# A change to a kernel

A Trainium2 kernel in Tile for eight cores. Each change is traced through the code before it is run; then its result is given, and at the end why.

## The inputs

From the reference program:

~~~python
D_MODEL = 1024
BATCH = 1
SEQ = 512
DEPTH = 2
DEC_BATCH = 1
DEC_SEQ = 256
PAST_LEN = 128
N_META = 16
BLOCK = 128
WINDOW = 128
N_HEADS = 8
N_KV_HEADS = 2
GQA_GROUP = N_HEADS // N_KV_HEADS
HEAD_DIM = 64
Q_DIM = N_HEADS * HEAD_DIM
KV_DIM = N_KV_HEADS * HEAD_DIM
POOL_DIM = D_MODEL // 2
POOL_WINDOWS = (2, 4, 8, 16)
N_POOL_GROUPS = len(POOL_WINDOWS)
POOL_GROUP = POOL_DIM // N_POOL_GROUPS
IN_DIM = Q_DIM + 2 * KV_DIM + POOL_DIM
MIX_DIM = Q_DIM + POOL_DIM
N_FOURIER_GROUPS = 4
FOURIER_GROUP = D_MODEL // N_FOURIER_GROUPS
D_FF = 2816
N_EVEN = (DEPTH + 1) // 2
N_ODD = DEPTH // 2
EPS = 1e-6
NEG_INF = -1e30
kernel_name = "hybrid_bidir_swa_pool_fnet_encoder"
_drawn_inputs = setup_float32
def setup_float32(seed: int = 0) -> dict:
    key = jax.random.key(0)
    ks = jax.random.split(key, 20)
    f32 = jnp.float32
    def nrm(k, shape, scale):
        return jax.random.normal(k, shape, f32) * scale
    def gain(k, shape):
        return 1.0 + 0.02 * jax.random.normal(k, shape, f32)
    return {
        "x_prompt": nrm(ks[0], (BATCH, SEQ, D_MODEL), 1.0),
        "x_sample": nrm(ks[1], (DEC_BATCH, DEC_SEQ, D_MODEL), 1.0),
        "meta_tokens": nrm(ks[2], (N_META, D_MODEL), 1.0),
        "norm_ffn1": gain(ks[3], (DEPTH, D_MODEL)),
        "ffn1_w_gate": nrm(ks[4], (DEPTH, D_MODEL, D_FF), D_MODEL ** -0.5),
        "ffn1_w_up": nrm(ks[5], (DEPTH, D_MODEL, D_FF), D_MODEL ** -0.5),
        "ffn1_w_down": nrm(ks[6], (DEPTH, D_FF, D_MODEL), D_FF ** -0.5),
        "norm_mix": gain(ks[7], (DEPTH, D_MODEL)),
        "w_in_ap": nrm(ks[8], (N_EVEN, D_MODEL, IN_DIM), D_MODEL ** -0.5),
        "attn_sink": nrm(ks[9], (N_EVEN, N_HEADS), 0.5),
        "pool_w": nrm(ks[10], (N_EVEN, N_POOL_GROUPS, POOL_GROUP, POOL_GROUP), POOL_GROUP ** -0.5),
        "pool_scale": gain(ks[11], (N_EVEN, POOL_DIM)),
        "w_out_ap": nrm(ks[12], (N_EVEN, MIX_DIM, D_MODEL), MIX_DIM ** -0.5),
        "w_out_fourier": nrm(ks[13], (N_ODD, D_MODEL, D_MODEL), D_MODEL ** -0.5),
        "norm_ffn2": gain(ks[14], (DEPTH, D_MODEL)),
        "ffn2_w_gate": nrm(ks[15], (DEPTH, D_MODEL, D_FF), D_MODEL ** -0.5),
        "ffn2_w_up": nrm(ks[16], (DEPTH, D_MODEL, D_FF), D_MODEL ** -0.5),
        "ffn2_w_down": nrm(ks[17], (DEPTH, D_FF, D_MODEL), D_FF ** -0.5),
        "norm_final": gain(ks[18], (D_MODEL,)),
    }
def setup_float32(seed=0):
    import zlib
    import numpy as np
    out = dict(_drawn_inputs(seed))
    spreads = {}
    factors = {'norm_ffn1': 5.222,
     'norm_mix': 3.657,
     'attn_sink': 60.352,
     'pool_scale': 5.024,
     'norm_ffn2': 6.078,
     'norm_final': 8.391}
    for name, (base, spread) in spreads.items():
        noise = np.random.default_rng([zlib.crc32(name.encode()), seed]).standard_normal(out[name].shape)
        drawn = base * np.exp(spread * noise) if base else spread * noise
        out[name] = __import__('jax').numpy.asarray(drawn.astype(out[name].dtype))
    for name, factor in factors.items():
        out[name] = (out[name] * factor).astype(out[name].dtype)
    return out
def setup_inputs():
    return {k: jnp.asarray(v).astype(jnp.bfloat16) for k, v in setup_float32(0).items()}
~~~

## The kernel

This version passes the check below.

~~~python
import math
import ml_dtypes
import numpy as np
import concourse.bass as bass
import concourse.tile as tile
from concourse import mybir
BF = mybir.dt.bfloat16
F32 = mybir.dt.float32
I32 = mybir.dt.int32
AF = mybir.ActivationFunctionType
ALU = mybir.AluOpType
ALL = ("core_a", "core_b", "hbm")
GROUPS = [list(range(8))]
EPS = 1e-6
D = 1024
FF = 352
MT = [(0, 128), (128, 128), (256, 96)]
CH = [
    dict(name="P1", seq=0, pos=0, T=256, tiles=[(0, 128), (128, 128)]),
    dict(name="P2", seq=0, pos=256, T=272, tiles=[(0, 128), (128, 128), (256, 16)]),
    dict(name="S", seq=1, pos=0, T=272, tiles=[(0, 128), (128, 128), (256, 16)]),
]
SEQS = [528, 272]
SEQ_TILES = [[(128 * i, min(128, L - 128 * i)) for i in range((L + 127) // 128)] for L in SEQS]
def input_shard_spec():
    return {
        "ffn1_w_gate": (None, None, ALL),
        "ffn1_w_up": (None, None, ALL),
        "ffn1_w_down": (None, ALL, None),
        "ffn2_w_gate": (None, None, ALL),
        "ffn2_w_up": (None, None, ALL),
        "ffn2_w_down": (None, ALL, None),
        "norm_mix": (None, ALL),
        "norm_ffn2": (None, ALL),
        "norm_final": (ALL,),
        "attn_sink": (None, ALL),
        "w_out_ap": (None, None, ALL),
        "w_out_fourier": (None, None, ALL),
    }
def _bf(a):
    return np.ascontiguousarray(np.asarray(a, dtype=np.float64).astype(np.float32).astype(ml_dtypes.bfloat16))
def _dft(n, rows, cols, scale, fn):
    k = (np.outer(rows, cols) % n).astype(np.float64)
    return fn(2 * np.pi * k / n) * scale
def _consts():
    c = {}
    c["ident"] = _bf(np.eye(128))
    p = np.arange(128)[:, None]
    col = np.arange(384)[None, :]
    dist = np.abs(p + 128 - col)
    c["pdist"] = _bf(np.where(dist <= 128, dist.astype(np.float64), 1e36))
    c["slopes"] = np.ascontiguousarray(np.tile((2.0 ** -(np.arange(8) + 1.0))[:, None, None], (1, 128, 1)).astype(np.float32))
    fr = np.arange(256)
    cf = _dft(256, fr, fr, 1.0 / 16.0, np.cos).reshape(2, 128, 256)
    sf = _dft(256, fr, fr, 1.0 / 16.0, np.sin).reshape(2, 128, 256)
    c["dftf"] = _bf(np.stack([cf, sf]).transpose(2, 0, 1, 3))
    for s, L in enumerate(SEQS):
        nt = len(SEQ_TILES[s])
        t = np.zeros((128, nt, 2, L))
        for i, (o, n) in enumerate(SEQ_TILES[s]):
            t[:n, i, 0] = _dft(L, np.arange(o, o + n), np.arange(L), L ** -0.5, np.cos)
            t[:n, i, 1] = -_dft(L, np.arange(o, o + n), np.arange(L), L ** -0.5, np.sin)
        c["dftl%d" % s] = _bf(t)
    nt = sum(len(x) for x in SEQ_TILES)
    pb = np.zeros((8, 128, nt, 144))
    for r in range(8):
        w = (2, 4, 8, 16)[r // 2]
        j = 0
        for s, L in enumerate(SEQS):
            B = np.zeros((L, L))
            for t in range(L):
                lo, hi = max(t - w // 2, 0), min(t + w - w // 2, L)
                B[lo:hi, t] = 1.0 / (hi - lo)
                B[t, t] -= 1.0
            for o, n in SEQ_TILES[s]:
                for q in range(144):
                    t = o - 8 + q
                    if 0 <= t < L:
                        pb[r, :n, j, q] = B[o : o + n, t]
                j += 1
    c["poolb"] = _bf(pb)
    return c
def kernel(tc, ins, outs):
    nc = tc.nc
    cst = {k: nc.inline_tensor(v, name="kc_" + k) for k, v in _consts().items()}
    pools = []
    def pool(name, bufs, psum=False):
        cm = tc.psum_pool(name=name, bufs=bufs) if psum else tc.sbuf_pool(name=name, bufs=bufs)
        pools.append(cm)
        return cm.__enter__()
    P = pool("persist", 1)
    X = pool("xload", 3)
    W = pool("work", 3)
    W2 = pool("work2", 2)
    PG = pool("pg", 2, True)
    PD = pool("pd", 3, True)
    PM = pool("pm", 1, True)
    def dma(out, in_, eng=None):
        return (eng or nc.sync).dma_start(out=out, in_=in_)
    def load(name, shape, dt, src, eng=None, tag=None):
        t = P.tile(shape, dt, name=name, tag=tag, bufs=3) if tag else P.tile(shape, dt, name=name)
        dma(t[:], src, eng)
        return t
    def x_rows(ch, off, n):
        src = ins["x_prompt"] if ch["seq"] == 0 else ins["x_sample"]
        a = ch["pos"] + off
        parts = []
        if a < 16:
            parts.append((0, 16 - a, ins["meta_tokens"][a:16, :]))
            parts.append((16 - a, n - (16 - a), src[0, 0 : a + n - 16, :]))
        else:
            parts.append((0, n, src[0, a - 16 : a - 16 + n, :]))
        return parts
    xt = {}
    def load_x(ci):
        for ti, (o, n) in enumerate(CH[ci]["tiles"]):
            t = X.tile([128, D], BF, name="xt", tag="xt", bufs=8)
            for p0, pn, src in x_rows(CH[ci], o, n):
                dma(t[p0 : p0 + pn, :], src)
            xt[ci, ti] = t
    wg, wu, wd = {}, {}, {}
    def load_w(f, l, which):
        k = (f, l)
        if which == "g":
            wg[k] = load("wg%d%d" % k, [128, 8, FF], BF, ins["ffn%d_w_gate" % f][l].rearrange("(k p) f -> p k f", p=128), tag="wg")
        elif which == "u":
            wu[k] = load("wu%d%d" % k, [128, 8, FF], BF, ins["ffn%d_w_up" % f][l].rearrange("(k p) f -> p k f", p=128), tag="wu")
        else:
            t = P.tile([128, 3, D], BF, name="wd%d%d" % k, tag="wd", bufs=3)
            src = ins["ffn%d_w_down" % f][l]
            dma(t[:, 0:2, :], src[0:256, :].rearrange("(k p) f -> p k f", p=128))
            dma(t[0:96, 2, :], src[256:352, :])
            wd[k] = t
    ident = P.tile([128, 128], BF, name="ident")
    grow = P.tile([8, 128], BF, name="grow")
    growb = P.tile([9, 128], BF, name="growb")
    gcol = P.tile([128, 17], F32, name="gcol")
    grow1 = P.tile([1, 128], BF, name="grow1")
    gcol1 = P.tile([128, 1], F32, name="gcol1")
    tiny = P.tile([1, 2], F32, name="tiny")
    G_MIX, G_F2, G_FIN, G_PS = [8, 9], [10, 11], 12, 13
    load_x(2)
    dma(ident[:], cst["ident"][:, :], nc.scalar)
    dma(grow[:], ins["norm_ffn1"][0].rearrange("(k p) -> k p", p=128), nc.scalar)
    nc.vector.memset(tiny[:], 0.0)
    nc.scalar.activation(tiny[:, 1:2], tiny[:, 0:1], AF.Silu)
    load_w(1, 0, "g")
    load_w(1, 0, "u")
    load_x(1)
    load_w(1, 0, "d")
    load_x(0)
    nc.gpsimd.dma_start(out=growb[0:2, :], in_=ins["norm_mix"][:, :])
    nc.gpsimd.dma_start(out=growb[2:4, :], in_=ins["norm_ffn2"][:, :])
    nc.gpsimd.dma_start(out=growb[4:5, :], in_=ins["norm_final"][:].rearrange("(o p) -> o p", o=1))
    nc.gpsimd.dma_start(out=growb[5:9, :], in_=ins["pool_scale"][0].rearrange("(g p) -> g p", p=128))
    pid_s = nc.sync.partition_id()
    pid_p = nc.tensor.partition_id()
    zeros = P.tile([128, 512], BF, name="zeros")
    nc.vector.memset(zeros[:], 0.0)
    ones = P.tile([128, 1], BF, name="ones")
    nc.vector.memset(ones[:], 1.0)
    hb = [P.tile([128, 8, c["T"] + 4], BF, name="hb" + c["name"]) for c in CH]
    own = [P.tile([128, c["T"] + 4], BF, name="own" + c["name"]) for c in CH]
    send = [P.tile([128, 8, c["T"]], BF, name="send" + c["name"]) for c in CH]
    recv = [P.tile([128, 8, c["T"]], BF, name="recv" + c["name"]) for c in CH]
    h = [P.tile([128, c["T"]], F32, name="h" + c["name"]) for c in CH]
    rbc = [None] * 3
    rtok = [None] * 3
    bg = []
    owner = []
    vt = [P.tile([128, 3], F32, name="v" + c["name"]) for c in CH]
    def drip(n=1):
        for _ in range(min(n, len(bg))):
            bg.pop(0)()
    def flush():
        drip(len(bg))
        del owner[:]
    def merge(old):
        new = bg[:]
        del bg[:]
        while old or new:
            if old:
                bg.append(old.pop(0))
            if new:
                bg.append(new.pop(0))
    def newton(v, r):
        d = {}
        def t(k, dt=F32):
            d[k] = W2.tile([128, 3], dt, name="n" + k, tag="n" + k)
            return d[k]
        def half_step(last):
            def f1():
                y = d["y"]
                nc.vector.tensor_tensor(t("a")[:], y[:], y[:], op=ALU.mult)
            def f2():
                nc.vector.scalar_tensor_tensor(t("b")[:], in0=d["a"][:], scalar=-0.5, in1=v[:], op0=ALU.mult, op1=ALU.mult)
            def f3():
                y = d["y"]
                o = r if last else t("z")
                nc.vector.scalar_tensor_tensor(o[:], in0=d["b"][:], scalar=1.5, in1=y[:], op0=ALU.add, op1=ALU.mult)
                d["y"] = o
            return [f1, f2, f3]
        def g1():
            nc.vector.tensor_single_scalar(t("s", I32)[:], v[:].bitcast(I32), 1, op=ALU.logical_shift_right)
        def g2():
            nc.vector.tensor_scalar(t("y")[:].bitcast(I32), d["s"][:], -1.0, float(0x5F3759DF), op0=ALU.mult, op1=ALU.add)
        return [g1, g2] + half_step(False) + half_step(True)
    def finish_stats(ci):
        owner.append(ci)
        r = W.tile([128, 3], F32, name="rt", tag="rt%d" % ci, bufs=2)
        rh = W.tile([128, 3], BF, name="rh", tag="rh%d" % ci, bufs=2)
        rl = W.tile([128, 3], BF, name="rl", tag="rl%d" % ci, bufs=2)
        rtok[ci] = (r, rh, rl)
        bg.extend(newton(vt[ci], r))
        bg.append(lambda: nc.vector.tensor_copy(rh[:], r[:]))
        bg.append(lambda: nc.vector.tensor_tensor(rl[:], r[:], rh[:], op=ALU.subtract))
    def seed_stats(ci, src):
        bg.append(lambda: nc.vector.tensor_scalar(vt[ci][:], src[:], 1.0 / D, EPS, op0=ALU.mult, op1=ALU.add))
    def prep_gains():
        ps = PM.tile([128, 16], BF, name="psg0", tag="pm")
        nc.tensor.transpose(ps[:, :8], grow[:], ident[:8, :8])
        nc.vector.tensor_copy(gcol[:, :8], ps[:, :8])
    def prep_gains2():
        ps = PM.tile([128, 16], BF, name="psg1", tag="pm")
        nc.tensor.transpose(ps[:, :9], growb[:], ident[:9, :9])
        nc.vector.tensor_copy(gcol[:, 8:17], ps[:, :9])
    sst = [P.tile([128, 3], F32, name="ss" + c["name"]) for c in CH]
    for t in sst:
        nc.vector.memset(t[:], 0.0)
    def pro_square(ci, ti):
        n = CH[ci]["tiles"][ti][1]
        x = xt[ci, ti]
        junk = W2.tile([128, D], BF, name="junk", tag="junk")
        if ci == 2 and ti == 1:
            nc.vector.tensor_tensor_reduce(junk[:n, :], x[:n, :], x[:n, :], 1.0, 0.0, ALU.mult, ALU.add, sst[ci][:n, ti : ti + 1])
        else:
            nc.scalar.activation(junk[:n, :], x[:n, :], AF.Square, accum_out=sst[ci][:n, ti : ti + 1])
    def pro_stats(ci):
        seed_stats(ci, sst[ci])
        finish_stats(ci)
    def pro_transpose(ci, spare=False):
        ch = CH[ci]
        for ti, (o, n) in enumerate(ch["tiles"]):
            x = xt[ci, ti]
            if spare:
                ps = PG.tile([128, 8, 128], BF, name="pst", tag="gu"[ti % 2])
            else:
                ps = PD.tile([128, 8, 128], BF, name="pst", tag="pd")
            for k in range(8):
                nc.tensor.transpose(ps[:, k, :n], x[:n, 128 * k : 128 * k + 128], ident[:n, :n])
            if (ci, ti) != (2, 1):
                nc.vector.tensor_tensor(hb[ci][:, :, o : o + n], ps[:, :, :n], gcol[:, 0:8].unsqueeze(2).broadcast_to([128, 8, n]), op=ALU.mult)
            else:
                for k in range(8):
                    nc.scalar.activation(hb[ci][:, k, o : o + n], ps[:, k, :n], AF.Copy, scale=gcol[:, k : k + 1])
    def pro_resid(ci):
        ch = CH[ci]
        ps2 = PM.tile([128, 512], BF, name="pst2", tag="pm")
        for ti, (o, n) in enumerate(ch["tiles"]):
            nc.tensor.transpose(ps2[:, o : o + n], xt[ci, ti][:n, bass.ds(pid_p * 128, 128)], ident[:n, :n])
        nc.scalar.copy(h[ci][:], ps2[:, : ch["T"]])
    def exchange_rs(ci):
        with tc.collective(replica_groups=GROUPS, shared_outs=[recv[ci][:]], sems=1, stream="c%d" % ci) as cc:
            inc = cc.remote_dma_broadcast_einops(recv[ci][:], send[ci][:], remote_sem=cc.sems[0], rearrange="R p S f -> S p R f")
            cc.wait_inc(cc.sems[0], inc, acquire=[recv[ci][:]])
    def exchange_ag(ci):
        with tc.collective(replica_groups=GROUPS, shared_outs=[hb[ci][:]], sems=1, stream="c%d" % ci) as cc:
            inc = cc.remote_dma_broadcast_einops(hb[ci][:], own[ci][:], remote_sem=cc.sems[0], repeat="R p f -> S p R f")
            cc.wait_inc(cc.sems[0], inc, acquire=[hb[ci][:]])
    relieve = [False]
    def publish1(ci, gain):
        T = CH[ci]["T"]
        sq = W.tile([128, 272], BF, name="sq", tag="sq")
        nc.scalar.activation(sq[:, :T], h[ci][:], AF.Square)
        if relieve[0]:
            nc.scalar.activation(own[ci][:, :T], h[ci][:], AF.Copy, scale=gain)
        else:
            nc.vector.tensor_scalar(own[ci][:, :T], h[ci][:], gain, None, op0=ALU.mult)
        return sq
    def token_sums(tl, sq, dst):
        ps = PM.tile([128, 4], F32, name="pss", tag="pm")
        nt = len(tl)
        full = sum(1 for _, n in tl if n == 128)
        for i, (o, n) in enumerate(tl):
            nc.tensor.matmul(ps[:n, i : i + 1], sq[:, o : o + n], ones[:], start=True, stop=True)
        cp = nc.scalar.copy if relieve[0] else nc.vector.tensor_copy
        cp(dst[:, 0:full], ps[:, :full])
        if full < nt:
            n = tl[-1][1]
            cp(dst[:n, full:nt], ps[:n, full:nt])
    def publish2(ci, sq):
        T = CH[ci]["T"]
        token_sums(CH[ci]["tiles"], sq, own[ci][:, T : T + 4])
        exchange_ag(ci)
    def norm_stats(ci, mix=False):
        T = CH[ci]["T"]
        old = []
        if mix:
            old = bg[:]
            del bg[:]
        else:
            flush()
        sv = W.tile([128, 3], F32, name="nsv", tag="nsv%d" % ci, bufs=2)
        bg.append(lambda: nc.vector.tensor_reduce(sv[:], hb[ci][:, :, T : T + 3].rearrange("p r t -> p t r"), axis=mybir.AxisListType.X, op=ALU.add))
        seed_stats(ci, sv)
        finish_stats(ci)
        merge(old)
    def norm_bc(ci):
        ch = CH[ci]
        if ci in owner:
            flush()
        _, rh, rl = rtok[ci]
        pb = PM.tile([128, 512], F32, name="prb", tag="pm")
        for i, (o, n) in enumerate(ch["tiles"]):
            for j, t in enumerate((rh, rl)):
                nc.tensor.matmul(pb[:, o : o + n], t[:n, i : i + 1].broadcast_to([n, 128]), ident[:n, :n], start=j == 0, stop=j == 1)
        b = W.tile([128, 272], F32, name="rb", tag="rb%d" % ci, bufs=1)
        nc.scalar.copy(b[:, : ch["T"]], pb[:, : ch["T"]])
        rbc[ci] = b
    scl = [0.5] * 3
    def ffn(ci, f, l, late=False, hooks={}, dve_evac=(2, 5), tanh=False):
        scl[ci] = 0.25 if tanh else 0.5
        T = CH[ci]["T"]
        key = (f, l)
        act = W2.tile([128, 3, 272], BF, name="act", tag="act")
        pgs, pus, pds, tg = {}, {}, {}, {}
        def hook(n):
            for fn in hooks.get(n, ()):
                fn()
        def gate(mi):
            m0, mn = MT[mi]
            pgs[mi] = pg = PG.tile([128, 512], F32, name="psg", tag="g")
            for k in range(8):
                nc.tensor.matmul(pg[:mn, :T], wg[key][:, k, m0 : m0 + mn], hb[ci][:, k, :T], start=k == 0, stop=k == 7)
        def up(mi):
            m0, mn = MT[mi]
            pus[mi] = pu = PG.tile([128, 512], F32, name="psu", tag="u")
            for k in range(8):
                nc.tensor.matmul(pu[:mn, :T], wu[key][:, k, m0 : m0 + mn], hb[ci][:, k, :T], start=k == 0, stop=k == 7)
        sg = {}
        def et(mi):
            m0, mn = MT[mi]
            sg[mi] = s = W.tile([128, 272], F32, name="sg", tag="sg")
            t = W.tile([128, 272], F32, name="tg", tag="tg")
            nc.vector.tensor_tensor(t[:mn, :T], pgs[mi][:mn, :T], rbc[ci][:mn, :T], op=ALU.mult)
            drip()
            if tanh:
                tg[mi] = t
                nc.scalar.activation(s[:mn, :T], t[:mn, :T], AF.Tanh, scale=0.5)
            else:
                nc.scalar.activation(s[:mn, :T], t[:mn, :T], AF.Silu)
        def eu(mi):
            m0, mn = MT[mi]
            if tanh:
                u = W.tile([128, 272], F32, name="sg2", tag="sg2")
                nc.vector.scalar_tensor_tensor(u[:mn, :T], in0=sg[mi][:mn, :T], scalar=1.0, in1=tg[mi][:mn, :T], op0=ALU.add, op1=ALU.mult)
                drip()
                sg[mi] = u
            nc.vector.tensor_tensor(act[:mn, mi, :T], pus[mi][:mn, :T], sg[mi][:mn, :T], op=ALU.mult)
            drip()
        def down(m, k0, k1):
            if k0 == 0:
                if m < 3 or m > 4:
                    pds[m] = PD.tile([128, 512], F32, name="psd", tag="pd")
                else:
                    pds[m] = PG.tile([128, 512], F32, name="psd", tag="gu"[m - 3])
            for ki in range(k0, k1):
                kn = MT[ki][1]
                nc.tensor.matmul(pds[m][:, :T], wd[key][:kn, ki, 128 * m : 128 * m + 128], act[:kn, ki, :T], start=ki == 0, stop=ki == 2)
        def evac(m):
            if m in dve_evac:
                nc.vector.tensor_copy(send[ci][:, m, :], pds[m][:, :T])
                drip()
            else:
                nc.scalar.copy(send[ci][:, m, :], pds[m][:, :T])
        gate(0)
        if not late:
            norm_bc(ci)
        hook("g0")
        up(0)
        if late:
            hook("p1")
            gate(1)
            hook("p2")
            norm_bc(ci)
            et(0)
            hook("u0")
            eu(0)
        else:
            et(0)
            hook("u0")
            eu(0)
            gate(1)
        hook("m0")
        up(1)
        et(1)
        hook("u1")
        eu(1)
        hook("m1")
        gate(2)
        et(2)
        hook("g2")
        up(2)
        eu(2)
        hook("m2")
        for m in range(5):
            down(m, 0, 2)
        for m in range(5):
            down(m, 2, 3)
            evac(m)
            hook("d%d" % m)
        for m in range(5, 8):
            down(m, 0, 3)
            evac(m)
            hook("d%d" % m)
        exchange_rs(ci)
        hook("end")
    half = {}
    def reduce_a(ci):
        T = CH[ci]["T"]
        a = W2.tile([128, 4, 272], BF, name="ra", tag="ra", bufs=1)
        nc.vector.tensor_tensor(a[:, :, :T], recv[ci][:, 0:4, :], recv[ci][:, 4:8, :], op=ALU.add)
        drip()
        b = W2.tile([128, 2, 272], BF, name="rb2", tag="rb2", bufs=1)
        nc.vector.tensor_tensor(b[:, :, :T], a[:, 0:2, :T], a[:, 2:4, :T], op=ALU.add)
        drip()
        half[ci] = b
    def reduce_b(ci, kind):
        T = CH[ci]["T"]
        b = half[ci]
        c = W2.tile([128, 272], F32, name="rc", tag="rc", bufs=1)
        nc.vector.tensor_tensor(c[:, :T], b[:, 0, :T], b[:, 1, :T], op=ALU.add)
        drip()
        if kind == "ffn":
            d = W2.tile([128, 272], F32, name="rd", tag="rd", bufs=1)
            nc.vector.scalar_tensor_tensor(d[:, :T], in0=c[:, :T], scalar=scl[ci], in1=rbc[ci][:, :T], op0=ALU.mult, op1=ALU.mult)
            drip()
            nc.vector.tensor_tensor(h[ci][:], h[ci][:], d[:, :T], op=ALU.add)
            drip()
        else:
            nc.vector.tensor_tensor(h[ci][:], h[ci][:], c[:, :T], op=ALU.add)
            drip()
    w_in = P.tile([128, 8, 256], BF, name="w_in")
    w_o = P.tile([128, 8, 128], BF, name="w_o")
    w_pg = P.tile([128, 4, 128], BF, name="w_pg")
    wpl = P.tile([128, 4, 128], BF, name="wpl")
    wplT = P.tile([128, 4, 128], BF, name="wplT")
    negd = P.tile([128, 384], BF, name="negd")
    bias = P.tile([128, 384], F32, name="abias")
    slp1 = P.tile([128, 1], F32, name="slp1")
    sinkb = P.tile([128, 1], BF, name="sinkb")
    sink = P.tile([128, 1], F32, name="sink")
    poolb = P.tile([128, 8, 144], BF, name="poolb")
    sbufs = [P.tile([128, 385], F32, name="s_%d" % i) for i in range(3)]
    def load_mixer():
        wi = ins["w_in_ap"][0]
        offs = [pid_s * 64, (pid_s // 4) * 64 + 512, (pid_s // 4) * 64 + 640, pid_s * 64 + 768]
        for q in range(4):
            dma(w_in[:, :, 64 * q : 64 * q + 64], wi[:, bass.ds(offs[q], 64)].rearrange("(k p) f -> p k f", p=128))
        wo = ins["w_out_ap"][0]
        dma(w_o[0:64, :, :], wo[0:512, :].rearrange("(r p) f -> p r f", p=64))
        dma(w_pg[:], wo[512:1024, :].rearrange("(g p) f -> p g f", p=128))
        dma(wpl[:], ins["pool_w"][0].rearrange("g c d -> c g d"))
        dma(negd[:], cst["pdist"][:, :])
        dma(slp1[:], cst["slopes"][bass.ds(pid_s, 1), :, :].rearrange("o p q -> (o p) q"))
        dma(grow1[:], ins["norm_ffn1"][1:2, bass.ds(pid_s * 128, 128)])
        dma(sinkb[:], ins["attn_sink"][0:1, 0:1].broadcast_to([128, 1]))
        dma(poolb[:], cst["poolb"][bass.ds(pid_s, 1), :, :, :].rearrange("o p t q -> (o p) t q"))
    def prep_mixer():
        pg1 = PD.tile([128, 2], BF, name="pg1", tag="pd")
        nc.tensor.transpose(pg1[:, 0:1], grow1[:], ident[:1, :1])
        nc.vector.tensor_copy(gcol1[:], pg1[:, 0:1])
        nc.vector.tensor_scalar(bias[:], negd[:], slp1[:], None, op0=ALU.mult)
        nc.vector.tensor_scalar(sink[:], sinkb[:], -1.0, None, op0=ALU.mult)
        for s in sbufs:
            nc.vector.tensor_copy(s[:, 384:385], sink[:])
        pt = PD.tile([128, 4, 128], BF, name="wplT", tag="pd")
        for g in range(4):
            nc.tensor.transpose(pt[:, g, :], wpl[:, g, :], ident[:])
        nc.vector.tensor_tensor(wplT[:], pt[:], gcol[:, G_PS : G_PS + 4].unsqueeze(2).broadcast_to([128, 4, 128]), op=ALU.mult)
    def prep_mixer2():
        for hf in range(2):
            pw = PD.tile([128, 4, 128], F32, name="pwc", tag="pd")
            for q in range(4):
                r = 4 * hf + q
                nc.tensor.matmul(pw[64:128, q, :], wplT[:, r // 2, 64 * (r % 2) : 64 * (r % 2) + 64], w_pg[:, r // 2, :], start=True, stop=True)
            nc.scalar.copy(w_o[64:128, 4 * hf : 4 * hf + 4, :], pw[64:128])
    qT = [P.tile([64, L], BF, name="qT%d" % s) for s, L in enumerate(SEQS)]
    kT = [P.tile([64, L], BF, name="kT%d" % s) for s, L in enumerate(SEQS)]
    vu = [[P.tile([128, 128], BF, name="vu%d_%d" % (s, i)) for i in range(len(SEQ_TILES[s]))] for s in range(2)]
    mixT = [P.tile([128, c["T"]], BF, name="mixT" + c["name"]) for c in CH]
    def in_proj(ci):
        ch = CH[ci]
        T, s, pos = ch["T"], ch["seq"], ch["pos"]
        st = {}
        def qk():
            st["pq"] = pq = PD.tile([128, 512], F32, name="pqk", tag="pd")
            for k in range(8):
                nc.tensor.matmul(pq[:, :T], w_in[:, k, 0:128], hb[ci][:, k, :T], start=k == 0, stop=k == 7)
        def v(i):
            o, n = ch["tiles"][i]
            st["v", i] = pv = PD.tile([128, 512], F32, name="pvu", tag="pd")
            for k in range(8):
                nc.tensor.matmul(pv[:n, :128], hb[ci][:, k, o : o + n], w_in[:, k, 128:256], start=k == 0, stop=k == 7)
        def ve(i):
            o, n = ch["tiles"][i]
            nc.scalar.activation(vu[s][(pos + o) // 128][:n, :], st["v", i][:n, :128], AF.Copy, scale=rtok[ci][0][:n, i : i + 1])
        def qke():
            pq = st["pq"]
            nc.vector.scalar_tensor_tensor(qT[s][:, pos : pos + T], in0=pq[0:64, :T], scalar=-0.125, in1=rbc[ci][0:64, :T], op0=ALU.mult, op1=ALU.mult)
            drip()
            nc.vector.tensor_tensor(kT[s][:, pos : pos + T], pq[64:128, :T], rbc[ci][64:128, :T], op=ALU.mult)
            drip()
        return qk, v, ve, qke
    class Attn:
        def __init__(self, s, i):
            self.s, self.i = s, i
            L = SEQS[s]
            self.q0, self.qn = SEQ_TILES[s][i]
            self.k0, self.k1 = max(0, self.q0 - 128), min(L, self.q0 + 256)
            self.kn = self.k1 - self.k0
            self.lo = 384 - self.kn
            self.kts = [j for j in range(len(SEQ_TILES[s])) if self.k0 <= SEQ_TILES[s][j][0] < self.k1]
        def score_pe(self):
            s, qn = self.s, self.qn
            self.ps = PG.tile([128, 512], F32, name="pqk2", tag="g")
            nc.tensor.matmul(self.ps[:qn, : self.kn], qT[s][:, self.q0 : self.q0 + qn], kT[s][:, self.k0 : self.k1], start=True, stop=True)
        def score(self, sb):
            qn, lo = self.qn, self.lo
            c0 = self.k0 - (self.q0 - 128)
            m = W.tile([128, 1], F32, name="am", tag="am")
            nc.vector.tensor_tensor_reduce(sb[:qn, lo:384], self.ps[:qn, : self.kn], bias[:qn, c0 : c0 + self.kn], 1.0, sink[:qn, :], ALU.add, ALU.min, m[:qn, :])
            drip()
            self.pe = W.tile([128, 385], BF, name="ape", tag="ape")
            self.den = W.tile([128, 1], F32, name="aden", tag="aden")
            nc.scalar.activation(self.pe[:qn, lo:385], sb[:qn, lo:385], AF.Exp, bias=m[:qn, :], scale=-1.0, accum_out=self.den[:qn, :])
        def normalize(self):
            qn, lo = self.qn, self.lo
            rec = W.tile([128, 1], F32, name="arec", tag="arec")
            nc.vector.reciprocal(rec[:qn, :], self.den[:qn, :])
            drip()
            self.pn = W.tile([128, 384], BF, name="apn", tag="apn")
            nc.vector.tensor_scalar(self.pn[:qn, lo:384], self.pe[:qn, lo:384], rec[:qn, :], None, op0=ALU.mult)
            drip()
        def flip(self):
            s, qn = self.s, self.qn
            pt = PM.tile([128, 3, 128], BF, name="apt", tag="pm")
            self.pT = W.tile([128, 3, 128], BF, name="apT", tag="apT")
            for a, j in enumerate(self.kts):
                ko, kk = SEQ_TILES[s][j]
                c = self.lo + ko - self.k0
                nc.tensor.transpose(pt[:kk, a, :qn], self.pn[:qn, c : c + kk], ident[:qn, :qn])
            nf = sum(1 for j in self.kts if SEQ_TILES[s][j][1] == 128)
            if nf:
                nc.scalar.copy(self.pT[:, :nf, :qn], pt[:, :nf, :qn])
            if nf < len(self.kts):
                kk = SEQ_TILES[s][self.kts[-1]][1]
                nc.scalar.copy(self.pT[:kk, nf, :qn], pt[:kk, nf, :qn])
        def mix(self):
            s, i, qn, q0 = self.s, self.i, self.qn, self.q0
            self.po = po = PG.tile([128, 512], F32, name="apo", tag="u")
            base = 0 if s == 0 else len(SEQ_TILES[0])
            srcs = [(i, 8, 0, qn)]
            if i > 0:
                srcs.append((i - 1, 136, 0, min(8, qn)))
            if i + 1 < len(SEQ_TILES[s]):
                srcs.append((i + 1, 0, qn - 8, 8))
            for a, (j, b0, o0, w) in enumerate(srcs):
                kk = SEQ_TILES[s][j][1]
                nc.tensor.matmul(po[64:128, o0 : o0 + w], vu[s][j][:kk, 64:128], poolb[:kk, base + j, b0 : b0 + w], start=a == 0, stop=a == len(srcs) - 1)
            for a, j in enumerate(self.kts):
                kk = SEQ_TILES[s][j][1]
                nc.tensor.matmul(po[0:64, :qn], vu[s][j][:kk, 0:64], self.pT[:kk, a, :qn], start=a == 0, stop=a == len(self.kts) - 1)
        def put(self):
            ci = 2 if self.s else (0 if self.i < 2 else 1)
            q0 = self.q0 - CH[ci]["pos"]
            nc.scalar.copy(mixT[ci][:, q0 : q0 + self.qn], self.po[:, : self.qn])
    def mix_ag(ci):
        with tc.collective(replica_groups=GROUPS, shared_outs=[recv[ci][:]], sems=1, stream="c%d" % ci) as cc:
            inc = cc.remote_dma_broadcast_einops(recv[ci][:], mixT[ci][:], remote_sem=cc.sems[0], repeat="R p f -> S p R f")
            cc.wait_inc(cc.sems[0], inc, acquire=[recv[ci][:]])
    def out_proj(ci):
        T = CH[ci]["T"]
        pf = PD.tile([128, 512], F32, name="pso", tag="pd")
        for r in range(8):
            nc.tensor.matmul(pf[:, :T], w_o[:, r, :], recv[ci][:, r, :], start=r == 0, stop=r == 7)
        nc.vector.tensor_tensor(h[ci][:], h[ci][:], pf[:, :T], op=ALU.add)
        drip()
    wf = P.tile([128, 8, 128], BF, name="wf")
    dftf = P.tile([128, 2, 2, 256], BF, name="dftf")
    dftl = [P.tile([128, len(SEQ_TILES[s]), 2, L], BF, name="dftl%d" % s) for s, L in enumerate(SEQS)]
    wcs = P.tile([128, 8, 256], BF, name="wcs")
    ftok = [[P.tile([128, 256], BF, name="ft%d_%d" % (s, i)) for i in range(len(SEQ_TILES[s]))] for s in range(2)]
    def gate_tile(t):
        v = t[:].rearrange("p a b -> p (a b)") if len(t.shape) == 3 else t[:].rearrange("p a b c -> p (a b c)")
        nc.vector.memset(v[0:1, 0:1], 0.0)
    def load_wf():
        gate_tile(wf)
        gate_tile(dftf)
        dma(wf[:], ins["w_out_fourier"][0].rearrange("(k p) f -> p k f", p=128))
        dma(dftf[:], cst["dftf"][:, :, :, :])
    def load_dft(s):
        gate_tile(dftl[s])
        dma(dftl[s][:], cst["dftl%d" % s][:, :, :, :])
    def prep_fourier(cs, m):
        wv = wf[:].rearrange("p (g k) f -> p g k f", k=2)
        ov = wcs[:].rearrange("p (g m) f -> p g m f", m=2)
        pw = PD.tile([128, 4, 128], F32, name="pwf", tag="pd")
        for k in range(2):
            nc.tensor.matmul(pw[:], dftf[:, cs, k, 128 * m : 128 * m + 128], wv[:, :, k, :], start=k == 0, stop=k == 1)
        nc.scalar.copy(ov[:, :, m, 128 * cs : 128 * cs + 128], pw[:])
    def fourier1(ci):
        ch = CH[ci]
        s, pos = ch["seq"], ch["pos"]
        flush()
        for i, (o, n) in enumerate(ch["tiles"]):
            pf = PG.tile([128, 512], F32, name="pf1", tag="g" if i % 2 else "u")
            for k in range(8):
                nc.tensor.matmul(pf[:n, :256], hb[ci][:, k, o : o + n], wcs[:, k, :], start=k == 0, stop=k == 7)
            nc.scalar.activation(ftok[s][(pos + o) // 128][:n, :], pf[:n, :256], AF.Copy, scale=rtok[ci][0][:n, i : i + 1])
    def fourier2(ci):
        ch = CH[ci]
        T, s, pos = ch["T"], ch["seq"], ch["pos"]
        pf = PD.tile([128, 512], F32, name="pf2", tag="pd")
        nt = len(SEQ_TILES[s])
        for i, (o, n) in enumerate(SEQ_TILES[s]):
            for cs in range(2):
                nc.tensor.matmul(pf[:, :T], ftok[s][i][:n, 128 * cs : 128 * cs + 128], dftl[s][:n, i, cs, pos : pos + T], start=i == 0 and cs == 0, stop=i == nt - 1 and cs == 1)
        nc.vector.tensor_tensor(h[ci][:], h[ci][:], pf[:, :T], op=ALU.add)
    fins = [[(16, 128), (144, 112)], [(0, 128), (128, 128), (256, 16)], [(16, 128), (144, 128)]]
    finw = [260, 388, 276]
    fin = [P.tile([128, w], BF, name="fin%d" % i) for i, w in enumerate(finw)]
    finall = [hb[0], P.tile([128, 8, finw[1]], BF, name="fina1"), hb[2]]
    def fin_init():
        for ci in range(3):
            nc.gpsimd.memset(fin[ci][:], 0.0)
    def fin_pub(ci, sq):
        tl = fins[ci]
        nt = len(tl)
        pt = PD.tile([128, 512], BF, name="pft", tag="pd")
        for i, (o, n) in enumerate(tl):
            nc.tensor.transpose(pt[:n, 128 * i : 128 * i + 128], own[ci][:, o : o + n], ident[:])
        full = sum(1 for _, n in tl if n == 128)
        nc.scalar.copy(fin[ci][:, : 128 * full], pt[:, : 128 * full])
        if full < nt:
            n = tl[-1][1]
            nc.scalar.copy(fin[ci][:n, 128 * full : 128 * nt], pt[:n, 128 * full : 128 * nt])
        token_sums(tl, sq, fin[ci][:, 128 * nt : 128 * nt + 4])
        with tc.collective(replica_groups=GROUPS, shared_outs=[finall[ci][:]], sems=1, stream="c%d" % ci) as cc:
            inc = cc.remote_dma_broadcast_einops(finall[ci][:], fin[ci][:], remote_sem=cc.sems[0], repeat="R p f -> S p R f")
            cc.wait_inc(cc.sems[0], inc, acquire=[finall[ci][:]])
    def fin_stats(ci, last=False):
        nt = len(fins[ci])
        r = W.tile([128, 3], F32, name="rf", tag="rf%d" % ci, bufs=1)
        sv = W.tile([128, 3], F32, name="fsv", tag="fsv%d" % ci, bufs=1)
        rtok[ci] = (r, None, None)
        flush()
        bg.append(lambda: nc.vector.tensor_reduce(sv[:, :nt], finall[ci][:, :, 128 * nt : 128 * nt + nt].rearrange("p r t -> p t r"), axis=mybir.AxisListType.X, op=ALU.add))
        if last:
            bg.append(lambda: nc.vector.tensor_scalar(vt[ci][:, :nt], sv[:, :nt], 1.0 / D, EPS, op0=ALU.mult, op1=ALU.add))
            rt = W.tile([128, 3], F32, name="frt", tag="frt%d" % ci, bufs=1)
            bg.append(lambda: nc.scalar.activation(rt[:, :nt], vt[ci][:, :nt], AF.Sqrt))
            bg.append(lambda: nc.vector.reciprocal(r[:, :nt], rt[:, :nt]))
        else:
            bg.append(lambda: nc.vector.tensor_scalar(vt[ci][:, :nt], sv[:, :nt], 1.0 / D, EPS, op0=ALU.mult, op1=ALU.add))
            bg.extend(newton(vt[ci], r))
    def fin_out(ci, engs):
        flush()
        for i, (o, n) in enumerate(fins[ci]):
            ot = X.tile([128, D], BF, name="ot", tag="xt", bufs=8)
            dst = ot[:n].rearrange("p (r f) -> p r f", r=8)
            src = finall[ci][:n, :, 128 * i : 128 * i + 128]
            sc = rtok[ci][0][:n, i : i + 1]
            if engs[i] == "v":
                nc.vector.tensor_scalar(dst, src, sc, None, op0=ALU.mult)
            elif engs[i] == "s":
                nc.scalar.activation(dst[:, 5:8], src[:, 5:8], AF.Copy, scale=sc)
                nc.vector.tensor_scalar(dst[:, 0:5], src[:, 0:5], sc, None, op0=ALU.mult)
            else:
                nc.scalar.activation(dst, src, AF.Copy, scale=sc)
            a0 = CH[ci]["pos"] + o - 16
            dma(outs[CH[ci]["seq"]][0, a0 : a0 + n, :], ot[:n])
    def pub(ci, kind, gain):
        st = {}
        def b():
            reduce_b(ci, "ffn" if kind == "fin" else kind)
        def c():
            st["sq"] = publish1(ci, gain)
        def d():
            publish2(ci, st["sq"])
        def e():
            fin_pub(ci, st["sq"])
        return (lambda: reduce_a(ci)), b, c, (e if kind == "fin" else d)
    def col(i):
        return gcol[:, i : i + 1]
    def later(f, l, q):
        def go():
            k = (f, l)
            d, t = {"g": (wg, "wg"), "u": (wu, "wu"), "d": (wd, "wd")}[q]
            w = 3 if q == "d" else 8
            tile_ = P.tile([128, w, D if q == "d" else FF], BF, name="%s%d%d" % (t, f, l), tag=t, bufs=3)
            nc.vector.memset(tile_[0:1, 0, 0:1], 0.0)
            if q == "d":
                nc.vector.memset(tile_[0:1, 2, 0:1], 0.0)
                src = ins["ffn%d_w_down" % f][l]
                dma(tile_[:, 0:2, :], src[0:256, :].rearrange("(k p) f -> p k f", p=128))
                dma(tile_[0:96, 2, :], src[256:352, :])
            else:
                src = ins["ffn%d_w_%s" % (f, "gate" if q == "g" else "up")][l]
                dma(tile_[:], src.rearrange("(k p) f -> p k f", p=128))
            d[k] = tile_
        return go
    def steady(prev, kind, gain, nxt, load=(), extra={}):
        hk = {}
        if prev is not None:
            a, b, c, d = pub(prev, kind, gain)
            hk = {"u1": [a] + list(load), "g2": [b], "m2": [c], "d1": [d]}
        if nxt is not None:
            hk["u0"] = [lambda: norm_stats(nxt)]
        for k, v in extra.items():
            hk[k] = hk.get(k, []) + v
        return hk
    def table(fn):
        nc.scalar.activation(tiny[:, 1:2], tiny[:, 0:1], fn)
    def warm(n):
        ps = PM.tile([128, 512], F32, name="pwarm", tag="pm")
        for _ in range(n):
            nc.tensor.matmul(ps[:], zeros[:, 0:128], zeros[:], start=True, stop=True)
    A = [Attn(0, i) for i in range(5)] + [Attn(1, i) for i in range(3)]
    turn = {t: k for k, t in enumerate((5, 6, 7, 4, 3, 2, 1, 0))}
    def seq(*fns):
        def go():
            for f in fns:
                f()
        return go
    def S(t):
        return lambda: A[t].score(sbufs[turn[t] % 3])
    def K(t):
        return lambda: A[t].score_pe()
    def Z(t):
        return lambda: A[t].normalize()
    def F(t):
        return lambda: A[t].flip()
    def N(t):
        return seq(A[t].normalize, A[t].flip)
    def hot(n):
        def go():
            for _ in range(n):
                ps = PD.tile([128, 512], F32, name="phot", tag="pd")
                nc.tensor.matmul(ps[:], zeros[:, 0:128], zeros[:], start=True, stop=True)
        return go
    def M(t):
        return lambda: A[t].mix()
    def U(t):
        return lambda: A[t].put()
    def NS(ci):
        return lambda: norm_stats(ci)
    def NB(ci):
        return lambda: norm_bc(ci)
    def MA(ci):
        return lambda: mix_ag(ci)
    def mixed(ci, first, gain):
        st = {}
        def c():
            st["sq"] = publish1(ci, gain)
        return (lambda: first(ci)), c, (lambda: publish2(ci, st["sq"]))
    def early(prev, kind, gain, extra={}, last="g2"):
        a, b, c, d = pub(prev, kind, gain)
        hk = {"u0": [a], "m0": [b], "u1": [c], last: [d]}
        for k, v in extra.items():
            hk[k] = hk.get(k, []) + v
        return hk
    def run():
        warm(7)
        for c in range(3):
            nc.gpsimd.memset(own[c][:], 0.0)
        for i in range(3):
            pro_square(2, i)
        prep_gains()
        pro_transpose(2)
        pro_stats(2)
        warm(3)
        ffn(2, 1, 0, late=True, hooks={
            "u0": [lambda: pro_resid(2), lambda: pro_square(1, 0), lambda: pro_square(1, 1)], "m0": [lambda: pro_transpose(1)],
            "u1": [lambda: pro_square(1, 2), lambda: pro_stats(1)],
            "m1": [lambda: pro_resid(1)], "m2": [load_mixer, later(2, 0, "g")]}, dve_evac=(1, 3, 5, 7))
        a, b, c, d = pub(2, "ffn", col(G_MIX[0]))
        hk = {
            "g0": [prep_gains2, lambda: pro_square(0, 0), lambda: pro_square(0, 1)],
            "u0": [a, b, later(2, 0, "u"), later(2, 0, "d")], "m0": [c],
            "u1": [lambda: pro_stats(0)], "g2": [d, lambda: table(AF.Exp)],
            "m2": [lambda: pro_transpose(0, True)], "d2": [lambda: norm_stats(2, mix=True)],
            "d5": [lambda: pro_resid(0)], "d6": [prep_mixer]}
        for q in (3, 4, 7):
            hk["d%d" % q] = [lambda: drip(2)]
        ffn(1, 1, 0, late=True, hooks=hk)
        fin_init()
        pieces = [(cs, m) for cs in range(2) for m in range(2)]
        ip = [in_proj(c) for c in range(3)]
        o, oc, od = zip(*[mixed(c, out_proj, col(G_F2[0])) for c in range(3)])
        a, b, c, d = pub(1, "ffn", col(G_MIX[0]))
        qk, v, ve, qke = ip[2]
        vs = [f for i in range(3) for f in (lambda i=i: v(i), lambda i=i: ve(i))]
        relieve[0] = True
        ffn(0, 1, 0, tanh=True, dve_evac=(), hooks={
            "g0": [qk, NB(2), qke], "u0": vs + [K(5), a], "m0": [S(5), K(6), b],
            "u1": [Z(5), S(6), c, load_wf], "m1": [F(5), K(7), Z(6), S(7)],
            "g2": [F(6), M(5), U(5), d, Z(7)], "m2": [M(6), U(6), F(7)],
            "d1": [M(7), U(7), MA(2)], "d2": [NS(1), drip], "d3": [lambda: drip(2)], "d4": [lambda: drip(2), prep_mixer2],
            "d5": [lambda: drip(2)], "d6": [lambda: drip(2)]})
        a, b, c, d = pub(0, "ffn", col(G_MIX[0]))
        qk1, v1, ve1, qke1 = ip[1]
        qk1()
        norm_bc(1)
        qke1()
        out_proj(2)
        oc[2]()
        v1(0)
        ve1(0)
        K(4)()
        K(3)()
        S(4)()
        v1(1)
        ve1(1)
        od[2]()
        v1(2)
        ve1(2)
        S(3)()
        Z(4)()
        a()
        F(4)()
        Z(3)()
        hot(2)()
        M(4)()
        U(4)()
        F(3)()
        b()
        c()
        hot(2)()
        M(3)()
        U(3)()
        norm_stats(2)
        d()
        hot(2)()
        qk0, v0, ve0, qke0 = ip[0]
        vs0 = [f for i in range(2) for f in (lambda i=i: v0(i), lambda i=i: ve0(i))]
        ffn(2, 2, 0, late=True, tanh=True, dve_evac=(), hooks={
            "g0": [lambda: norm_stats(0, mix=True)], "u0": [qk0], "m0": [NB(0), qke0] + vs0 + [K(2)], "u1": [S(2)],
            "m1": [K(1), S(1), Z(2)],
            "g2": [F(2), K(0), S(0), Z(1)], "m2": [M(2), U(2), MA(1), F(1), Z(0)],
            "d1": [M(1), U(1), F(0)], "d3": [M(0), U(0), MA(0)], "d6": [o[1], oc[1]], "d7": [od[1]]})
        relieve[0] = False
        table(AF.Silu)
        prep_fourier(*pieces[0])
        prep_fourier(*pieces[1])
        out_proj(0)
        oc[0]()
        a, b, c, d = pub(2, "ffn", gcol1[:])
        a()
        prep_fourier(*pieces[2])
        norm_stats(1)
        od[0]()
        flush()
        prep_fourier(*pieces[3])
        b()
        c()
        ffn(1, 2, 0, late=True, hooks={
            "u1": [d, later(1, 1, "g"), later(1, 1, "u")], "m1": [NS(0)]})
        ffn(0, 2, 0, hooks=steady(1, "ffn", gcol1[:], 2, load=[later(1, 1, "d"), later(2, 1, "g")]))
        ffn(2, 1, 1, hooks=steady(0, "ffn", gcol1[:], 1, load=[later(2, 1, "u")]))
        ffn(1, 1, 1, hooks=steady(2, "ffn", col(G_MIX[1]), 0, load=[lambda: load_dft(1), later(2, 1, "d")]))
        f2, fc, fd = zip(*[mixed(c, fourier2, col(G_F2[1])) for c in range(3)])
        ffn(0, 1, 1, hooks=early(1, "ffn", col(G_MIX[1]), extra={
            "g0": [NS(2)], "u1": [lambda: load_dft(0)], "m1": [lambda: fourier1(2)], "m2": [f2[2], fc[2]],
            "d0": [fd[2]], "d3": [NS(1)]}))
        fourier1(1)
        norm_stats(2)
        a, b, c, d = pub(0, "ffn", col(G_MIX[1]))
        ffn(2, 2, 1, late=True, hooks={
            "g0": [a, b, c], "u0": [d], "g2": [NS(0)], "m2": [lambda: fourier1(0)],
            "d1": [f2[1], fc[1]], "d3": [f2[0], fd[1]], "d5": [fc[0]]})
        fd[0]()
        norm_stats(1)
        hot(4)()
        a, b, c, d = pub(2, "fin", col(G_FIN))
        ffn(1, 2, 1, late=True, hooks={"p1": [flush], "p2": [a], "u0": [b], "m0": [c], "u1": [NS(0)], "d0": [d]})
        hk = steady(1, "fin", col(G_FIN), None)
        hk["d3"] = hk.pop("d1")
        hk["m1"] = [lambda: fin_stats(2)]
        hk["d5"] = [lambda: fin_out(2, "vv")]
        ffn(0, 2, 1, hooks=hk)
        table(AF.Sqrt)
        a, b, c, d = pub(0, "fin", col(G_FIN))
        flush()
        a()
        b()
        c()
        d()
        fin_stats(1, last=True)
        fin_out(1, "ava")
        fin_stats(0, last=True)
        fin_out(0, "vs")
    ET = mybir.EngineType
    with tc.manual_schedule(engines={ET.PE, ET.Activation, ET.DVE}):
        run()
    for cm in reversed(pools):
        cm.__exit__(None, None, None)
~~~

## The check

Each version is built for the chip and then run in the instruction-level simulator with its race detector on. The run must end, and the outputs must be finite and agree with the reference within bounds. A version can fail by a data race, a semaphore race, a deadlock, NaN or inf, wrong values, a read of memory that it has not written, or a refusal by the build. The simulator fills memory that was never written with NaN and refuses most reads of bytes that still belong to an earlier tile. Tile gives a tile its slot at its first write; tiles of one tag take their slots in the order in which the code first writes them, while other ready work may be reordered; a deadlock over slots is found when the kernel is built.

## Change 1, to the kernel above

~~~diff
--- before.py
+++ after.py
@@ -318,7 +318,7 @@
         nc.scalar.copy(b[:, : ch["T"]], pb[:, : ch["T"]])
         rbc[ci] = b
     scl = [0.5] * 3
-    def ffn(ci, f, l, late=False, hooks={}, dve_evac=(2, 5), tanh=False):
+    def ffn(ci, f, l, scaled=False, late=False, hooks={}, dve_evac=(2, 5), tanh=False):
         scl[ci] = 0.25 if tanh else 0.5
         T = CH[ci]["T"]
         key = (f, l)
@@ -354,6 +354,11 @@
             if tanh:
                 u = W.tile([128, 272], F32, name="sg2", tag="sg2")
                 nc.vector.scalar_tensor_tensor(u[:mn, :T], in0=sg[mi][:mn, :T], scalar=1.0, in1=tg[mi][:mn, :T], op0=ALU.add, op1=ALU.mult)
+                drip()
+                sg[mi] = u
+            elif scaled:
+                u = W.tile([128, 272], F32, name="sg2", tag="sg2")
+                nc.vector.scalar_tensor_tensor(u[:mn, :T], in0=sg[mi][:mn, :T], scalar=scl[ci], in1=rbc[ci][:mn, :T], op0=ALU.mult, op1=ALU.mult)
                 drip()
                 sg[mi] = u
             nc.vector.tensor_tensor(act[:mn, mi, :T], pus[mi][:mn, :T], sg[mi][:mn, :T], op=ALU.mult)
@@ -649,13 +654,41 @@
         with tc.collective(replica_groups=GROUPS, shared_outs=[finall[ci][:]], sems=1, stream="c%d" % ci) as cc:
             inc = cc.remote_dma_broadcast_einops(finall[ci][:], fin[ci][:], remote_sem=cc.sems[0], repeat="R p f -> S p R f")
             cc.wait_inc(cc.sems[0], inc, acquire=[finall[ci][:]])
+    identf = P.tile([128, 128], F32, name="identf")
+    gfin = P.tile([128, 128], BF, name="gfin")
+    facc = P.tile([128, 2], F32, name="facc")
+    def fin_init2():
+        nc.vector.memset(facc[:], 0.0)
+        nc.vector.memset(gfin[0:1, 0:1], 0.0)
+        dma(gfin[:], ins["norm_final"][:].rearrange("(o p) -> o p", o=1).broadcast_to([128, 128]))
+        nc.scalar.copy(identf[:], ident[:])
+    def fin_tail(ci):
+        tl = fins[ci]
+        nt = len(tl)
+        pts = []
+        for i, (o, n) in enumerate(tl):
+            pt = PG.tile([128, 512], F32, name="ptl", tag="gu"[i % 2])
+            nc.tensor.matmul(pt[:n, :128], h[ci][:, o : o + n], identf[:], start=True, stop=False)
+            pts.append(pt)
+        for i, (o, n) in enumerate(tl):
+            for r in range(8):
+                nc.tensor.matmul(pts[i][:n, :128], recv[ci][:, r, o : o + n], ident[:], start=False, stop=r == 7)
+        for i, (o, n) in enumerate(tl):
+            j = W2.tile([128, D], BF, name="junk", tag="junk")
+            nc.scalar.activation(j[:n, :128], pts[i][:n, :128], AF.Square, accum_out=facc[:n, i : i + 1])
+            nc.vector.tensor_tensor(fin[ci][:n, 128 * i : 128 * i + 128], pts[i][:n, :128], gfin[:n, :], op=ALU.mult)
+        nc.vector.tensor_copy(fin[ci][:, 128 * nt : 128 * nt + nt], facc[:, :nt])
+        with tc.collective(replica_groups=GROUPS, shared_outs=[finall[ci][:]], sems=1, stream="c%d" % ci) as cc:
+            inc = cc.remote_dma_broadcast_einops(finall[ci][:], fin[ci][:], remote_sem=cc.sems[0], repeat="R p f -> S p R f")
+            cc.wait_inc(cc.sems[0], inc, acquire=[finall[ci][:]])
     def fin_stats(ci, last=False):
         nt = len(fins[ci])
         r = W.tile([128, 3], F32, name="rf", tag="rf%d" % ci, bufs=1)
         sv = W.tile([128, 3], F32, name="fsv", tag="fsv%d" % ci, bufs=1)
         rtok[ci] = (r, None, None)
         flush()
-        bg.append(lambda: nc.vector.tensor_reduce(sv[:, :nt], finall[ci][:, :, 128 * nt : 128 * nt + nt].rearrange("p r t -> p t r"), axis=mybir.AxisListType.X, op=ALU.add))
+        part = finall[ci][:, :, 128 * nt : 128 * nt + nt]
+        bg.append(lambda: nc.vector.tensor_reduce(sv[:, :nt], part.rearrange("p r t -> p t r"), axis=mybir.AxisListType.X, op=ALU.add))
         if last:
             bg.append(lambda: nc.vector.tensor_scalar(vt[ci][:, :nt], sv[:, :nt], 1.0 / D, EPS, op0=ALU.mult, op1=ALU.add))
             rt = W.tile([128, 3], F32, name="frt", tag="frt%d" % ci, bufs=1)
@@ -877,7 +910,7 @@
         norm_stats(2)
         a, b, c, d = pub(0, "ffn", col(G_MIX[1]))
         ffn(2, 2, 1, late=True, hooks={
-            "g0": [a, b, c], "u0": [d], "g2": [NS(0)], "m2": [lambda: fourier1(0)],
+            "g0": [a, b, c, fin_init2], "u0": [d], "g2": [NS(0)], "m2": [lambda: fourier1(0)],
             "d1": [f2[1], fc[1]], "d3": [f2[0], fd[1]], "d5": [fc[0]]})
         fd[0]()
         norm_stats(1)
@@ -888,16 +921,13 @@
         hk["d3"] = hk.pop("d1")
         hk["m1"] = [lambda: fin_stats(2)]
         hk["d5"] = [lambda: fin_out(2, "vv")]
-        ffn(0, 2, 1, hooks=hk)
+        ffn(0, 2, 1, hooks=hk, scaled=True)
         table(AF.Sqrt)
-        a, b, c, d = pub(0, "fin", col(G_FIN))
         flush()
-        a()
-        b()
-        c()
-        d()
         fin_stats(1, last=True)
-        fin_out(1, "ava")
+        fin_out(1, "vva")
+        hot(8)()
+        fin_tail(0)
         fin_stats(0, last=True)
         fin_out(0, "vs")
     ET = mybir.EngineType
~~~

### Trace

**Step 1, the diff in order.**
- `ffn` gains `scaled=False` as fourth parameter.
- `eu` gains an `elif scaled` branch. It writes a `sg2` tile (pool W) from `sg[mi]`, `scl[ci]` and `rbc[ci]`.
- New persistent tiles are `identf` F32 [128,128], `gfin` BF [128,128] and `facc` F32 [128,2]. `fin_init2` fills them.
- `fin_tail` uses PG tags `g` and `u`, the `junk` tag, `h`, `recv`, `fin` and a gather into `finall`.
- `fin_stats` takes its slice as `part` before the lambda.
- `fin_init2` is hooked at `g0` of `ffn(2, 2, 1)`.
- At the end, `ffn(0, 2, 1)` is scaled, `pub(0, "fin", ...)` goes, and `fin_out(1, "vva")`, `hot(8)` and `fin_tail(0)` follow.

**Step 2, the shifted parameter.** Does any caller pass `late` by position? Every call gives three positional arguments and then keywords, for example `ffn(2, 2, 1, late=True, ...)`. None is displaced.

**Step 3, the scaling algebra.** Before, `act = pu * silu(pg*rbc)`, and `reduce_b` computed `h += c * scl * rbc` with `scl` 0.5. Now `u = sg * 0.5 * rbc` and `act = pu * u`. The factor depends on the token alone, which is the free index of `act`, so it commutes with the down matmul over channels. Each `recv[0][:, r, :]` is then already the scaled share, and `h + sum_r recv` is the residual. `scl[0]` is set to 0.5 at entry because `tanh` is false. `rbc[0]` is written by `norm_bc(ci)` after `gate(0)`, before `et(0)` and `eu(0)`. For mi=2, `mn` is 96, and rows 0:96 of `sg`, `rbc` and `u` are used alike. Nothing applies the factor twice, since `reduce_b(0)` is gone from this last phase.

**Step 4, the new DVE operands in `eu`.** Both inputs are SBUF F32 starting at partition 0, so the Trainium skill's warning about two Vector inputs in different quadrants does not bite. `sg2` has three slots and is written three times; its earlier tanh tiles were consumed long before. The extra `drip()` calls only pop pending work sooner, in list order.

**Step 5, who writes the new tiles.** `fin_init2` zeroes all of `facc`, writes one element of `gfin`, then loads all of it, and copies `ident` to `identf`. `norm_final` is sharded `(ALL,)`, so a core holds 1024/8 = 128 values. The `[1,128]` view broadcast to `[128,128]` matches `gfin`, and the dtype is BF on both sides, so the sync queue needs no cast. The one-element memset and the DMA overlap, and Tile orders that write after write. All of it is issued a full phase before `fin_tail`.

**Step 6, space.** Per partition, rounded to 32 bytes, the old persistent pool is:
- `wg`, `wu`, `wd`: 16896 + 16896 + 18432 = 52224.
- Identity, gains, `zeros`, `ones`: 2240.
- `hb` 12992, `own` 1696, `send` 12800, `recv` 12800, `h` 3200, `vt` and `sst` 192: 43680.
- Mixer weights and score buffers: 18624.
- `qT`, `kT`, `vu`, `mixT`: 6848.
- Fourier tiles: 26112.
- `fin` 1920 and `fina1` 6208: 8128.

That is 157856. The `xt` tag adds 16384, W 23008 and W2 13120 (`junk` 4096, `act` 3264, reductions 5440, Newton tiles 320), which makes 210368. The new tiles add 512 + 256 + 32 = 800, giving 211168. The usable space is about 208 KiB, so about 1,600 bytes remain. `sg2` and `junk` are tags that already existed.

**Step 7, the accumulation in `fin_tail`.** `fins[0]` is [(16,128),(144,112)].
- For i=0, `pt` is tag `g`, the stationary operand is `h[0][:, 16:144]` and the moving one `identf`, both F32. The output is [128,128].
- For i=1, `pt` is tag `u`, with `h[0][:, 144:256]`, output [112,128].

Then r=0 to 7 add `recv[0][:, r, o:o+n]` transposed through `ident`, all BF, with `stop` at r=7. Could the second `start=True` clear the first group's bits? The skill's PSUM page has `first_mm` clear a whole bank over the written quadrants, but live tiles of `g` and `u` are in different banks. Both groups survive. The start matmul covers exactly the partitions and columns that the later ones use. Mixing F32 and BF products in one group meets no stated objection: PSUM accumulates in F32, and each instruction's two operands agree in dtype. The result is tokens on partitions and this core's 128 channels on columns.

**Step 8, PSUM slots and engine pairs.** Are `g` and `u` free? Their last tiles in `ffn(0, 2, 1)` are the down outputs m=3 and m=4, evacuated by ScalarE before m=5. `hot(8)` rotates three `pd` slots with unread matmuls; the last `pd` tiles were evacuated by `evac(5..7)`, so no cycle forms. ScalarE's Square and VectorE's multiply both read `pts[i]`. A simultaneous read would be a collision, but Tile serialises a same-bank pair of two engines inside one tensor, which closes it.

**Step 9, statistics and published bytes.** Square sends its row sum to `facc[:n, i]`. Rows 112:128 of column 1 keep the memset zero. `fin[0]` is 260 wide: columns 0:128, 128:256 and the sums at 256:258. Rows 112:128 of the second block and columns 258:260 hold `fin_init`'s zeros, so the whole-tile broadcast reads nothing unwritten. `finall[0]` is `hb[0]`, [128,8,260], matching. `fin_stats` sums the eight partials at 256:258, divides by D, adds EPS, then takes the root and reciprocal. The sums are rounded to BF in `fin`, as `token_sums` into `fin` also did, so accuracy is of the same kind. The old `h * gain` becomes multiplication by `gfin` along the columns, the same channel order.

**Step 10, order across the exchange.** `recv[0]` is acquired by `wait_inc` in `exchange_rs(0)`, and Tile ties the matmul reads to it. `h[0]` was last written by `f2[0]`, the Fourier update. `hb[0]` is overwritten by the gather only under `shared_outs`, after this core's gate and up matmuls that read it. On ScalarE, `fin_out(1)` comes ahead of Square, but it depends on core gather 1, launched at `d3` of the previous phase, which needs nothing from `fin_tail`. No circular wait appears.

**Step 11, remaining edits.** `part` is only a view formed earlier; the read is still traced in the lambda, after the gather. `"vva"` covers three tiles, and each branch exists. `flush()` before `fin_stats(1)` empties leftovers, and `fin_out` flushes again before reading `rtok`.

**Step 12, weighing.** The riskiest access is the F32-then-BF accumulation read in `pts[i]` by two engines. Separate `g` and `u` tiles and Tile's bank ordering close it. The space margin of about 1,600 bytes is the other thin place. No fault was found, so the forecast is that the run ends with matching outputs.

Verdict before the run: it passes the check (chance of passing: 83 in 100).

### Result

The version passed the check.

## Why change 1 passed

A near version produced NaN or inf:

~~~text
concourse.bass_interp.WorkerFailure: Worker process crashed during simulation: 1 (exit code 1), 2 (exit code 1), 3 (exit code 1), 6 (exit code 1), 8 (exit code 1)
Worker 1 raised bass_rust.NonfiniteError: fin0_229 has 2 nan elements, 0.006009615384615385%
(The other workers' errors are in this exception's `raised`, and on stderr.)
~~~

From that version to this one:

~~~diff
--- before.py
+++ after.py
@@ -657,5 +657,7 @@
     identf = P.tile([128, 128], F32, name="identf")
     gfin = P.tile([128, 128], BF, name="gfin")
+    facc = P.tile([128, 2], F32, name="facc")
     def fin_init2():
+        nc.vector.memset(facc[:], 0.0)
         nc.vector.memset(gfin[0:1, 0:1], 0.0)
         dma(gfin[:], ins["norm_final"][:].rearrange("(o p) -> o p", o=1).broadcast_to([128, 128]))
@@ -664,5 +666,4 @@
         tl = fins[ci]
         nt = len(tl)
-        acc = fin[ci][:].bitcast(F32)
         pts = []
         for i, (o, n) in enumerate(tl):
@@ -675,10 +676,11 @@
         for i, (o, n) in enumerate(tl):
             j = W2.tile([128, D], BF, name="junk", tag="junk")
-            nc.scalar.activation(j[:n, :128], pts[i][:n, :128], AF.Square, accum_out=acc[:n, 64 * nt + i : 64 * nt + i + 1])
+            nc.scalar.activation(j[:n, :128], pts[i][:n, :128], AF.Square, accum_out=facc[:n, i : i + 1])
             nc.vector.tensor_tensor(fin[ci][:n, 128 * i : 128 * i + 128], pts[i][:n, :128], gfin[:n, :], op=ALU.mult)
+        nc.vector.tensor_copy(fin[ci][:, 128 * nt : 128 * nt + nt], facc[:, :nt])
         with tc.collective(replica_groups=GROUPS, shared_outs=[finall[ci][:]], sems=1, stream="c%d" % ci) as cc:
             inc = cc.remote_dma_broadcast_einops(finall[ci][:], fin[ci][:], remote_sem=cc.sems[0], repeat="R p f -> S p R f")
             cc.wait_inc(cc.sems[0], inc, acquire=[finall[ci][:]])
-    def fin_stats(ci, last=False, f32=False):
+    def fin_stats(ci, last=False):
         nt = len(fins[ci])
         r = W.tile([128, 3], F32, name="rf", tag="rf%d" % ci, bufs=1)
@@ -686,5 +688,5 @@
         rtok[ci] = (r, None, None)
         flush()
-        part = finall[ci][:].bitcast(F32)[:, :, 64 * nt : 65 * nt] if f32 else finall[ci][:, :, 128 * nt : 128 * nt + nt]
+        part = finall[ci][:, :, 128 * nt : 128 * nt + nt]
         bg.append(lambda: nc.vector.tensor_reduce(sv[:, :nt], part.rearrange("p r t -> p t r"), axis=mybir.AxisListType.X, op=ALU.add))
         if last:
@@ -927,5 +929,5 @@
         hot(8)()
         fin_tail(0)
-        fin_stats(0, last=True, f32=True)
+        fin_stats(0, last=True)
         fin_out(0, "vs")
     ET = mybir.EngineType
~~~

The easiest place to break is the pair of square sums appended to `fin[0]`, a BF tile of 260 columns. The passing version accumulates them in the F32 tile `facc`, then `nc.vector.tensor_copy(fin[ci][:, 128 * nt : 128 * nt + nt], facc[:, :nt])` rounds them into BF columns 256 and 257. Every element the gather sends is then an ordinary BF number, and `fin_stats` reads it as BF.

The near version wrote `accum_out=acc[:n, 64 * nt + i : 64 * nt + i + 1]` through `fin[ci][:].bitcast(F32)`. F32 words 128 and 129 cover BF columns 256 to 259. The low half of a sum is arbitrary mantissa bits, and read as BF it can have an all-ones exponent, which is NaN where the remaining fraction bits are not all zero.

The message fits. It names `fin0_229`, and 2 elements at 0.006009615384615385% gives 33280 = 128 × 260, the shape of `fin[0]`. That the two are low halves is likely; the message gives no columns. Only five workers crashed, which fits data-dependent bits.

The simulator judges finiteness in the dtype of the view through which an operand is read, and the gather reads `fin[ci][:]` with no bitcast, so as BF. The near version's F32 reader undid the bitcast, so a byte-for-byte copy might have worked on a chip; not run.

The trace in hindsight. The forecast was right. Step 9 decided it: the sums are "rounded to BF in `fin`", written as BF and read as BF. It argued this as accuracy, not finiteness, so the risk that the near version met went unnamed. Step 12 ranked the two-engine read of `pts[i]` as riskiest instead.

Recounted: 157856 + 16384 + 23008 + 13120 = 210368, plus 800 gives 211168, leaving about 1,600 of about 208 KiB. The 260-column layout and the 0.5 factor also hold.

The result settles, for the simulator, the space fit and the mixed F32 and BF accumulation group. The bank ordering in step 8 rests on Tile serialising the pair. Step 7's "meets no stated objection" rested on the absence of a rule. None of this was run on a chip.

To carry over. When a kernel packs F32 statistics into a BF tile for an exchange, check that the bytes are finite in the dtype of every view that reads them, here the BF view that the exchange reads: a converting copy keeps them so, a bitcast write does not.
